# Two residual layers with token mixing and product-key expert retrieval

A Trainium2 kernel in raw Bass, and a series of changes to it. Each change is traced through the code, then its result is given.

The sync engine streams weight tiles through the four slots of `w_raw`; the scalar engine makes a high part, the GPSIMD engine a low part, and the tensor engine multiplies both by split operands in `project`. In each layer's expert phase, 128 tiles of `u{l}` are projected, evacuated with Gelu into `act_ring` and stored to `act_dram`, while the vector engine selects experts. One-hot matmuls then build gates in `ps[2]` and `ps[3]`; the scalar engine copies them into the two halves of `gate_st`, which overlays `shared`, and stores each half to `gate_dram`. Afterwards `load_products` reads both DRAM buffers back, and `accumulate` multiplies their products by the `v{l}` tiles into all eight banks. Only semaphores order the engines: `g_mm` and `g_ev` guard the gate banks, `g_st` and `act_st` count 16 for each store, and `evac` counts evacuated tiles.

## The inputs

The reference program's inputs, by name, type and shape:

~~~text
x: float32 [1, 512, 1024]
c: float32 [1, 1024]
mod_w: float32 [2, 1024, 6144]
mod_b: float32 [2, 6144]
norm1_g: float32 [2, 1024]
norm2_g: float32 [2, 1024]
ev_w_in: float32 [1, 1024, 2048]
ev_conv_w: float32 [1, 31, 512]
ev_conv_b: float32 [1, 512]
ev_cln_g: float32 [1, 512]
ev_cln_b: float32 [1, 512]
ev_gln_g: float32 [1, 512]
ev_gln_b: float32 [1, 512]
ev_ws: float32 [1, 4, 128, 128]
ev_bs: float32 [1, 4, 128]
ev_w_out: float32 [1, 1024, 1024]
od_w_in: float32 [1, 1024, 3072]
od_conv_w: float32 [1, 3, 1024]
od_w_out: float32 [1, 1024, 1024]
pk_wq: float32 [2, 1024, 2048]
pk_subkeys: float32 [2, 2, 128, 128]
pk_u: float32 [2, 16384, 1024]
pk_v: float32 [2, 16384, 1024]
final_g: float32 [1024]
~~~

## The kernel

This version passes the check below. Parts that the changes do not touch are left out, as marked.

~~~python
from contextlib import ExitStack
import numpy as np
import concourse.bass as bass
from concourse import mybir
F32 = mybir.dt.float32
F32R = mybir.dt.float32r
BF16 = mybir.dt.bfloat16
U32 = mybir.dt.uint32
I32 = mybir.dt.int32
ALU = mybir.AluOpType
ACT = mybir.ActivationFunctionType
AX_X = mybir.AxisListType.X
P = 128
D = 1024
KC = D // P
T = 512
EPS = 1e-6
AC = 512 // P
TAPS = 31
HEADS = 8
TOPK = 16
NK = 128
TB = T // P
LOWEST = -3.0e38
MOD_TILES = 2 * 6 * KC
EV_IN, EV_OUT, OD_IN, OD_OUT = 16, KC, 3 * KC, KC
Q_TILES, EXPERT_TILES = 2 * HEADS, NK
BASE = {}
EVAC = {}
# ... lines 30 to 36 left out
TILES = _g
RING = 4
assert all(b % RING == 0 for b in BASE.values()) and MOD_TILES % RING == 0
TILES_PER_BLOCK = 12
GROUP = 8
HALF = 64
TAIL_TILES = EXPERT_TILES - TB * TILES_PER_BLOCK - T // GROUP
ROWS = [(a, TOPK // (a + 1)) for a in range(TOPK // 2)]
OFFS = np.cumsum([0] + [n for _, n in ROWS]).tolist()
NCAND = OFFS[-1] + TOPK // 2
COLS = {}
# ... lines 48 to 53 left out
NCOLS = _c
def build(nc, stream, mod_stream, x_in, cols_in, sk_in, ws_in, bs_in, out, act_dram, gate_dram):
    with ExitStack() as ctx:
        def sb(name, shape, dt=F32):
            return ctx.enter_context(nc.sbuf_tensor(name, shape, dt))
        def sem(name):
            return ctx.enter_context(nc.semaphore(name))
        ps = [ctx.enter_context(nc.psum_tensor(f"bank{i}", [P, 512], F32)) for i in range(8)]
# ... lines 62 to 67 left out
        shared = sb("shared", [P, 16384])
        oh_i = sb("oh_i", [P, 2, GROUP, NK], BF16)
        oh_j = sb("oh_j", [P, 2, GROUP, 3, NK], BF16)
        act_ring = sb("act_ring", [P, RING, T])
        i_t = sb("i_t", [P, T])
# ... lines 73 to 104 left out
        def part(at, *dims):
            n = int(np.prod(dims))
            v = shared[:, at:at + n]
            if len(dims) == 2:
                return v.rearrange("p (a b) -> p a b", a=dims[0])
            if len(dims) == 3:
                return v.rearrange("p (a b c) -> p a b c", a=dims[0], b=dims[1])
            return v
        sq = part(0, KC, T)
        PAD = TAPS - 1
# ... lines 115 to 127 left out
        pick = part(4096, TOPK, NCAND)
        scores = part(8192, TB, 2 * HEADS, NK)
        gate_st = part(0, 2, NK, HALF)
        g_ring = part(0, RING, T)
        prod = part(2048, 2, T)
# ... lines 133 to 136 left out
        g_ld = [sem(f"g_ld{i}") for i in range(RING)]
        g_st = [sem(f"g_st{i}") for i in range(2)]
        names = ("inputs consts mod_done c_ready mod_ready hi_ready lo_ready tile_done evac hh_ready hl_ready "
                 "x_ready sq_ready ssum var_ready sd_ready t_ready glu_done act_chain dve_chain pool_chain "
                 "ln_mm ln_sqd ln_var ln_sd ln_t ln_out v_tr v_tok_ready mixed mixed_read bout "
                 "top_step out_ready stored sc_mm sc_ev topk exp_in exp_out tr_mm tr_read "
                 "oh_ready g_mm g_ev p_ready ph_ready pl_ready z_free").split()
        S = {n: sem(n) for n in names}
        def col(name, i):
            return cols[:, COLS[name] + i:COLS[name] + i + 1]
        def modc(l, which, k):
            i = l * 6 * KC + which * KC + k
            return mod[:, i:i + 1]
        block = ctx.enter_context(nc.Block())
        @block.sync
        def _(sp):
            sp.dma_start(cols[:], cols_in).then_inc(S["inputs"], 16)
            sp.dma_start(sk[:], sk_in).then_inc(S["inputs"], 16)
            sp.dma_start(ws[:], ws_in).then_inc(S["inputs"], 16)
            sp.dma_start(bs[:], bs_in).then_inc(S["inputs"], 16)
            sp.dma_start(x[:], x_in).then_inc(S["inputs"], 16)
            def load_mod(grp, s, wait):
                if wait:
                    sp.wait_ge(S["mod_done"], grp * RING + s - RING + 1)
                sp.dma_start(w_raw[:, s, :], mod_stream[grp * RING + s]).then_inc(ld[s], 16)
            for s in range(RING):
                load_mod(0, s, False)
            with sp.Fori(1, MOD_TILES // RING) as i:
                for s in range(RING):
                    load_mod(i, s, True)
            def load(grp, s):
                sp.wait_ge(S["hi_ready"], grp * RING + s - RING + 1)
                sp.wait_ge(S["lo_ready"], grp * RING + s - RING + 1)
                sp.dma_start(w_raw[:, s, :], stream[grp * RING + s]).then_inc(ld[s], 16)
            for s in range(RING):
                sp.wait_ge(S["mod_done"], MOD_TILES - RING + s + 1)
                sp.dma_start(w_raw[:, s, :], stream[s]).then_inc(ld[s], 16)
            at = 1
            for l in range(2):
                first = BASE[f"v{l}"] // RING
                with sp.Fori(at, first) as i:
                    for s in range(RING):
                        load(i, s)
                def load_products(j4, s):
                    sp.dma_start(act_ring[:, s, :], act_dram[j4 * RING + s]).then_inc(act_ld[s], 16)
                    sp.dma_start(g_ring[:, s, :].rearrange("p (b t) -> p b t", t=HALF),
                                 gate_dram[:, :, j4 * RING + s, :].rearrange("b p t -> p b t")
                                 ).then_inc(g_ld[s], 16)
                for s in range(RING):
                    load(first, s)
                for r in range(RING):
                    sp.wait_ge(act_st[r], 16 * (l + 1) * EXPERT_TILES // RING)
                for r in range(2):
                    sp.wait_ge(g_st[r], 16 * ((l + 1) * T // HALF // 2 + 1))
                for s in range(RING):
                    load_products(0, s)
                with sp.Fori(1, EXPERT_TILES // RING) as i:
                    for s in range(RING):
                        load(i + first, s)
                        sp.wait_ge(S["p_ready"], i * RING + (l * EXPERT_TILES + s - RING + 1))
                        load_products(i, s)
                at = first + EXPERT_TILES // RING
            for k in range(KC):
                sp.wait_ge(S["out_ready"], k + 1)
                sp.dma_start(out[:, k, :], sq[:, k, :]).then_inc(S["stored"], 16)
            sp.wait_ge(S["stored"], 16 * KC)
        @block.gpsimd
        def _(pool):
            nc.gpsimd.memset(ones[:], 1.0)
            nc.gpsimd.iota(iota_i[:], [[1, P]], base=0, channel_multiplier=0)
            nc.gpsimd.memset(ident[:], 0.0).then_inc(S["pool_chain"], 1)
            pool.wait_ge(S["pool_chain"], 1)
            nc.gpsimd.affine_select(out=ident[:], in_=ident[:], compare_op=ALU.not_equal, fill=1.0, base=0,
                                    pattern=[[-1, P]], channel_multiplier=1)
            pool.wait_ge(S["inputs"], 80)
            nc.gpsimd.affine_select(out=ws[:], in_=ws[:], compare_op=ALU.is_ge, fill=0.0, base=0,
                                    pattern=[[0, AC], [1, P]], channel_multiplier=-1).then_inc(S["consts"], 1)
            with pool.Fori(0, TILES // RING) as i:
                for s in range(RING):
                    pool.wait_ge(S["hi_ready"], i * RING + s + 1)
                    nc.gpsimd.tensor_tensor(w_lo[:, s % 2, :], w_raw[:, s, :], w_hi[:, s % 2, :].bitcast(F32),
                                            ALU.subtract).then_inc(S["lo_ready"], 1)
        @block.scalar
        def _(act):
            chain = [0]
            def link(ins):
                chain[0] += 1
                ins.then_inc(S["act_chain"], 1)
                act.wait_ge(S["act_chain"], chain[0])
            def make_hi(grp, s, first=False):
                grp, s = grp + s // RING, s % RING
                act.wait_ge(ld[s], (grp + MOD_TILES // RING) * 16 + 16)
                if not first:
                    act.wait_ge(S["tile_done"], grp * RING + s - 1)
                nc.scalar.activation(w_hi[:, s % 2, :], w_raw[:, s, :], ACT.Copy).then_inc(S["hi_ready"], 1)
            def evacuate(grp, s, dst, func, bank, **kw):
                act.wait_ge(S["tile_done"], grp * RING + s + 1)
                nc.scalar.activation(dst, ps[bank][:], func, **kw).then_inc(S["evac"], 1)
            def step(g, dst, func, **kw):
                evacuate(g // RING, g % RING, dst, func, g % 2, **kw)
                make_hi(g // RING, g % RING + 2)
            def norm_act(n, shift):
                act.wait_ge(S["x_ready"], XR[n])
                for k in range(KC):
                    nc.scalar.activation(sq[:, k, :], x[:, k, :], ACT.Square).then_inc(S["sq_ready"], 1)
                act.wait_ge(S["var_ready"], n + 1)
                nc.scalar.activation(stat[:, 1, :], stat[:, 0, :], ACT.Sqrt).then_inc(S["sd_ready"], 1)
                if shift is None:
                    return
                for k in range(KC):
                    act.wait_ge(S["t_ready"], n * KC + k + 1)
                    nc.scalar.activation(h_hi[:, k, :], sq[:, k, :], ACT.Identity, bias=shift(k)
                                         ).then_inc(S["hh_ready"], 1)
            def ln_act(m, src, finish):
                act.wait_ge(S["ln_t"], 2 * m + 1)
                for c in range(AC):
                    ins = nc.scalar.activation(ln_sq[:, c, :], src[:, c, :], ACT.Square)
                ins.then_inc(S["ln_sqd"], 1)
                act.wait_ge(S["ln_var"], m + 1)
                nc.scalar.activation(stat[:, 1, :], stat[:, 0, :], ACT.Sqrt).then_inc(S["ln_sd"], 1)
                act.wait_ge(S["ln_t"], 2 * m + 2)
                finish()
            def residual_act(name, l):
                base = BASE[name]
                for k in range(KC):
                    if k >= 2:
                        act.wait_ge(S["x_ready"], XR[{"ev_out": 0, "od_out": 2}[name]] + k - 1)
                    step(base + k, z[:, k % 2, :], ACT.Identity, scale=modc(l, 2, k))
            def peer_act(l):
                base = BASE[f"q{l}"]
                for i in range(Q_TILES):
                    step(base + i, q[:, i, :], ACT.Copy)
                for grp in range(TB * 4):
                    act.wait_ge(S["sc_mm"], l * TB * 4 + grp + 1)
                    nc.scalar.copy(scores[:, grp // 4, 4 * (grp % 4):4 * (grp % 4) + 4, :],
                                   ps[2 + grp % 2][:].rearrange("p (a b) -> p a b", a=4)
                                   ).then_inc(S["sc_ev"], 1)
                first = BASE[f"u{l}"] // RING
                def expert_step(grp, s):
                    rounds = grp + l * EXPERT_TILES // RING
                    if not (isinstance(grp, int) and grp == 0 and l == 0):
                        act.wait_ge(act_st[s], rounds * 16)
                    evacuate(grp + first, s, act_ring[:, s, :], ACT.Gelu, s % 2)
                    make_hi(grp + first, s + 2)
                    act.wait_ge(S["evac"], EVAC[f"u{l}"] + grp * RING + s + 1)
                    act.dma_start(act_dram[grp * RING + s], act_ring[:, s, :]).then_inc(act_st[s], 16)
                per = TILES_PER_BLOCK // RING
                def block_steps(b, skip=0):
                    for r in range(skip, per):
                        if r == per - 1:
                            act.wait_ge(S["exp_in"], l * TB + b + 1)
                            nc.scalar.activation(gate[:], best_v[:], ACT.Exp).then_inc(S["exp_out"], 1)
                        for s in range(RING):
                            expert_step(b * per + r, s)
                for s in range(RING):
                    expert_step(0, s)
                block_steps(0, 1)
                with act.Fori(1, TB) as b:
                    block_steps(b)
                at = TB * per
                with act.Fori(0, TB) as b:
                    for half in range(2):
                        act.wait_ge(g_st[half], b * 16 + (l * TB + 1) * 16)
                        with act.Fori(0, HALF // GROUP // RING) as r:
                            for s in range(RING):
                                expert_step(b * 4 + half * 2 + r + at, s)
                                for w in range(2):
                                    act.wait_ge(S["g_mm"], b * 32 + r * 8 + (l * 2 * T // GROUP + half * 16 + 2 * s + w + 1))
                                    nc.scalar.copy(
                                        gate_st[:, half, :, bass.ds(r * (RING * GROUP) + (s * GROUP + 4 * w), 4)]
                                        .rearrange("p j t -> p t j"),
                                        ps[2 + w][:].rearrange("p (t j) -> p t j", t=4)).then_inc(S["g_ev"], 1)
                        act.wait_ge(S["g_ev"], b * 32 + (l * 2 * T // GROUP + half * 16 + 16 + 2))
                        act.dma_start(gate_dram[b * 2 + half], gate_st[:, half, :, :]).then_inc(g_st[half], 16)
                at += T // GROUP // RING
                with act.Fori(at, EXPERT_TILES // RING) as i:
                    for s in range(RING):
                        expert_step(i, s)
                first = BASE[f"v{l}"] // RING
                def prod_hi(grp, s, head=False):
                    grp, s = grp + s // RING, s % RING
                    act.wait_ge(S["p_ready"], grp * RING + (l * EXPERT_TILES + s + 1))
                    if not head:
                        act.wait_ge(S["tile_done"], (grp + first) * RING + s - 1)
                    nc.scalar.activation(h_hi[:, s % 2, :], prod[:, s % 2, :], ACT.Copy).then_inc(S["ph_ready"], 1)
                prod_hi(0, 0, True)
                last = EXPERT_TILES // RING - 1
                with act.Fori(0, last) as i:
                    for s in range(RING):
                        prod_hi(i, s + 1)
                        make_hi(i + first, s + 2)
                for s in range(RING):
                    if s < RING - 1:
                        prod_hi(last, s + 1)
                    if (last + first) * RING + s + 2 < TILES:
                        make_hi(last + first, s + 2)
            for half in range(2):
                act.sem_inc(g_st[half], 16)
            act.sem_inc(S["g_ev"], 2)
            act.wait_ge(S["inputs"], 80)
            nc.scalar.activation(c_act[:], cols[:, COLS["c"]:COLS["c"] + KC], ACT.Silu).then_inc(S["c_ready"], 1)
            make_hi(0, 0, True)
            make_hi(0, 1, True)
            act.wait_ge(S["mod_ready"], 1)
            norm_act(0, lambda k: modc(0, 0, k))
            for c in range(AC):
                if c >= 2:
                    act.wait_ge(S["glu_done"], c - 1)
                step(2 * c, z[:, 2 * (c % 2), :], ACT.Copy)
                step(2 * c + 1, z[:, 2 * (c % 2) + 1, :], ACT.Sigmoid)
            for c in range(AC):
                step(8 + c, v_c[:, c, :], ACT.Gelu)
            for c in range(AC):
                step(12 + c, u_c[:, c, :], ACT.Gelu)
            def finish_v():
                for c in range(AC):
                    nc.scalar.activation(v_c[:, c, :], v_c[:, c, :], ACT.Identity, bias=col("gln_b", c)
                                         ).then_inc(S["ln_out"], 1)
                for c in range(AC):
                    act.wait_ge(S["v_tr"], c + 1)
                    nc.scalar.copy(v_tok[:, c, :], ps[2 + c % 2][:]).then_inc(S["v_tok_ready"], 1)
            def finish_a():
                for c in range(AC):
                    ins = nc.scalar.activation(conv[:, c, :], conv[:, c, :], ACT.Silu, bias=col("cln_b", c))
                link(ins)
                for c in range(AC):
                    nc.scalar.activation(h_hi[:, c, :], conv[:, c, :], ACT.Copy).then_inc(S["hh_ready"], 1)
                for c in range(AC):
                    act.wait_ge(S["bout"], c + 1)
                    nc.scalar.activation(h_hi[:, AC + c, :], u_c[:, c, :], ACT.Copy).then_inc(S["hh_ready"], 1)
            ln_act(0, v_c, finish_v)
            ln_act(1, conv, finish_a)
            residual_act("ev_out", 0)
            norm_act(1, lambda k: modc(0, 3, k))
            peer_act(0)
            norm_act(2, lambda k: modc(1, 0, k))
            for c in range(KC):
                g = BASE["od_in"] + 3 * c
                if c >= 1:
                    act.wait_ge(S["z_free"], c)
                for w in range(3):
                    evacuate((g + w) // RING, (g + w) % RING, zc[:, w, :], ACT.Copy, (g + w) % 2)
                    make_hi((g + w) // RING, (g + w) % RING + 2)
            for c in range(KC):
                act.wait_ge(S["z_free"], c + 1)
                nc.scalar.activation(h_hi[:, c, :], y_c[:, c, :], ACT.Copy).then_inc(S["hh_ready"], 1)
            residual_act("od_out", 1)
            norm_act(3, lambda k: modc(1, 3, k))
            peer_act(1)
            norm_act(4, None)
        @block.vector
        def _(dve):
            chain = [0]
            def link(ins, plus=0):
                chain[0] += 1
                ins.then_inc(S["dve_chain"], 1)
                dve.wait_ge(S["dve_chain"], plus + chain[0])
            V = nc.vector
            def inverse_root():
                link(V.reciprocal(stat[:, 2, :], stat[:, 1, :]))
                link(V.tensor_tensor(stat[:, 3, :], stat[:, 2, :], stat[:, 2, :], ALU.mult))
                link(V.tensor_tensor(stat[:, 3, :], stat[:, 3, :], stat[:, 0, :], ALU.mult))
                link(V.tensor_scalar(stat[:, 3, :], stat[:, 3, :], -0.5, 1.5, ALU.mult, ALU.add))
                link(V.tensor_tensor(stat[:, 2, :], stat[:, 2, :], stat[:, 3, :], ALU.mult))
            def norm_dve(n, gain_col, shift):
# ... lines 402 to 405 left out
                for k in range(KC):
                    ins = V.scalar_tensor_tensor(out=sq[:, k, :], in0=x[:, k, :], scalar=gain_col(k),
                                                 in1=stat[:, 2, :], op0=ALU.mult, op1=ALU.mult)
                    ins.then_inc(S["t_ready"] if shift else S["out_ready"], 1)
                if not shift:
                    return
# ... lines 412 to 431 left out
            def residual_dve(name):
                for k in range(KC):
                    dve.wait_ge(S["evac"], EVAC[name] + k + 1)
                    V.tensor_tensor(x[:, k, :], x[:, k, :], z[:, k % 2, :], ALU.add).then_inc(S["x_ready"], 1)
            def peer_dve(l):
                LINKS = 20
                base = chain[0]
                with dve.Fori(0, TB) as b:
                    plus = b * LINKS
                    def chained(ins):
                        link(ins, plus)
                    def then_top(ins):
                        link(ins, plus)
                        dve.sem_inc(S["top_step"], 1)
                    dve.wait_ge(S["sc_ev"], b * 4 + (l * TB * 4 + 4))
                    if True:
                        dve.wait_ge(S["sc_ev"], (l + 1) * TB * 4)
                    then_top(V.tensor_copy(work[:], scores[:, bass.ds(b, 1), :, :].rearrange("p o a b -> p (o a) b")))
                    for hp in range(2 * HEADS):
# ... lines 451 to 490 left out
                    for h in range(HEADS):
                        V.tensor_tensor(pick[:], best_f[:, h, :].unsqueeze(2).to_broadcast([P, TOPK, NCAND]),
                                        iota_f[:, 0:NCAND].unsqueeze(1).to_broadcast([P, TOPK, NCAND]),
                                        ALU.is_equal).then_inc(S["topk"], 1)
                        dve.wait_ge(S["topk"], b * 24 + (l * TB * 24 + 3 * h + 1))
                        V.tensor_tensor(pick[:], pick[:], code[:, h, :].unsqueeze(1).to_broadcast([P, TOPK, NCAND]),
                                        ALU.mult).then_inc(S["topk"], 1)
                        dve.wait_ge(S["topk"], b * 24 + (l * TB * 24 + 3 * h + 2))
                        V.tensor_reduce(best_e[:, h, :], pick[:], AX_X, ALU.add).then_inc(S["topk"], 1)
                        dve.wait_ge(S["topk"], b * 24 + (l * TB * 24 + 3 * h + 3))
                    chained(V.tensor_copy(expert[:], best_e[:].rearrange("p h k -> p (h k)")))
                    V.tensor_scalar(expert_i[:], expert[:], 7, None, ALU.logical_shift_right)
                    chained(V.tensor_scalar(expert_j[:], expert[:], NK - 1, None, ALU.bitwise_and))
                    V.tensor_copy(i_f[:], expert_i[:])
                    chained(V.tensor_copy(j_f[:], expert_j[:]))
                    dve.wait_ge(S["exp_out"], b + (l * TB + 1))
                    chained(V.tensor_reduce(gate_z[:], gate[:], AX_X, ALU.add))
                    chained(V.reciprocal(gate_z[:], gate_z[:]))
                    V.tensor_tensor(gate[:], gate[:], gate_z[:].unsqueeze(2).to_broadcast([P, HEADS, TOPK]),
                                    ALU.mult).then_inc(S["tr_read"], 1)
                    dve.wait_ge(S["tr_mm"], b + (l * TB + 1))
                    V.tensor_copy(i_t[:, bass.ds(b * P, P)], ps[4][:, 0:P])
                    V.tensor_copy(j_t[:, bass.ds(b * P, P)], ps[4][:, P:2 * P])
                    chained(V.tensor_copy(gate_t[:, 2, bass.ds(b * P, P)], ps[4][:, 2 * P:3 * P]))
                    assert chain[0] - base == LINKS, chain[0] - base
                chain[0] = base + TB * LINKS
                for part_no in range(2):
                    link(V.tensor_copy(gate_bf[:], gate_t[:, 2, :]))
                    link(V.tensor_copy(gate_t[:, part_no, :], gate_bf[:]))
                    link(V.tensor_tensor(gate_t[:, 2, :], gate_t[:, 2, :], gate_t[:, part_no, :], ALU.subtract))
                groups = l * T // GROUP
                def one_hots(r, s, head):
                    if not head:
                        dve.wait_ge(S["g_mm"], r * 4 + (2 * (groups + s) - 2))
                    for n in range(GROUP):
                        t = bass.ds(r * (2 * GROUP) + (s * GROUP + n), 1)
                        V.tensor_scalar(oh_i[:, s, n, :], iota_bf[:], i_t[:, t], None, ALU.is_equal)
                        for w in range(3):
                            ins = V.tensor_scalar(oh_j[:, s, n, w, :], iota_bf[:], j_t[:, t], gate_t[:, w, t],
                                                  ALU.is_equal, ALU.mult)
                    ins.then_inc(S["oh_ready"], 1)
                for s in range(2):
                    one_hots(0, s, l == 0)
                with dve.Fori(1, T // GROUP // 2) as r:
                    for s in range(2):
                        one_hots(r, s, False)
                first = BASE[f"v{l}"]
                def gated(grp, s, head=False):
                    grp, s = grp + s // RING, s % RING
                    dve.wait_ge(act_ld[s], grp * 16 + (l * EXPERT_TILES // RING + 1) * 16)
                    dve.wait_ge(g_ld[s], grp * 16 + (l * EXPERT_TILES // RING + 1) * 16)
                    if not head:
                        dve.wait_ge(S["pl_ready"], grp * RING + (l * EXPERT_TILES + s - 1))
                    V.tensor_tensor(prod[:, s % 2, :], act_ring[:, s, :], g_ring[:, s, :], ALU.mult
                                    ).then_inc(S["p_ready"], 1)
                def prod_lo(grp, s):
                    dve.wait_ge(S["ph_ready"], grp * RING + (l * EXPERT_TILES + s + 1))
                    V.tensor_tensor(h_lo[:, s % 2, :], prod[:, s % 2, :], h_hi[:, s % 2, :].bitcast(F32),
                                    ALU.subtract).then_inc(S["pl_ready"], 1)
# ... lines 550 to 609 left out
            for c in range(KC):
                dve.wait_ge(S["hh_ready"], KC + c + 1)
                src = conv[:, c, :] if c < AC else u_c[:, c - AC, :]
                V.tensor_tensor(h_lo[:, c, :], src, h_hi[:, c, :].bitcast(F32), ALU.subtract
                                ).then_inc(S["hl_ready"], 1)
# ... lines 615 to 640 left out
        def _(pe):
            MM = nc.tensor.matmul
            def operands_ready(grp, s):
                pe.wait_ge(S["hi_ready"], grp * RING + s + 1)
                pe.wait_ge(S["lo_ready"], grp * RING + s + 1)
            def project(grp, s, banked):
                operands_ready(grp, s)
                if banked is not None:
                    pe.wait_ge(S["evac"], banked - 1)
                o = ps[s % 2][:]
                for k in range(KC):
                    hi = w_hi[:, s % 2, k * P:(k + 1) * P]
                    lo = w_lo[:, s % 2, k * P:(k + 1) * P]
                    MM(o, hi, h_hi[:, k, :], start=(k == 0), stop=False)
                    MM(o, hi, h_lo[:, k, :], start=False, stop=False)
                    ins = MM(o, lo, h_hi[:, k, :], start=False, stop=(k == KC - 1))
                ins.then_inc(S["tile_done"], 1)
            def projections(name, n):
                g, b = BASE[name] // RING, EVAC[name]
                if b == 0:
                    for s in range(RING):
                        project(g, s, None if s < 2 else s)
                    g, b, n = g + 1, b + RING, n - RING
                with pe.Fori(0, n // RING) as i:
                    for s in range(RING):
                        project(i + g, s, i * RING + (b + s))
            def operand_built(r):
                pe.wait_ge(S["hh_ready"], (r + 1) * KC)
                pe.wait_ge(S["hl_ready"], (r + 1) * KC)
            def sum_squares(n):
                for k in range(KC):
                    pe.wait_ge(S["sq_ready"], n * KC + k + 1)
                    ins = MM(ps[5][:], ones[:], sq[:, k, :], start=(k == 0), stop=(k == KC - 1))
                ins.then_inc(S["ssum"], 1)
            def ln_sums(m, src):
                for c in range(AC):
                    ins = MM(ps[4][:], ones[:], src[:, c, :], start=(c == 0), stop=(c == AC - 1))
                ins.then_inc(S["ln_mm"], 1)
                pe.wait_ge(S["ln_sqd"], m + 1)
                for c in range(AC):
                    ins = MM(ps[4][:], ones[:], ln_sq[:, c, :], start=(c == 0), stop=(c == AC - 1))
                ins.then_inc(S["ln_mm"], 1)
            def peer_pe(l):
                projections(f"q{l}", Q_TILES)
                pe.wait_ge(S["evac"], EVAC[f"u{l}"])
                for grp in range(TB * 4):
                    b = grp // 4
                    if grp >= 2:
                        pe.wait_ge(S["sc_ev"], l * TB * 4 + grp - 1)
                    for w in range(4):
                        hp = 4 * (grp % 4) + w
                        ins = MM(ps[2 + grp % 2][:, w * NK:(w + 1) * NK], q[:, hp, b * P:(b + 1) * P],
                                 sk[:, l, hp % 2, :], start=True, stop=True)
                    ins.then_inc(S["sc_mm"], 1)
                first, banked = BASE[f"u{l}"] // RING, EVAC[f"u{l}"]
                per = TILES_PER_BLOCK // RING
                with pe.Fori(0, TB) as b:
                    with pe.Fori(0, per) as r:
                        for s in range(RING):
                            project(b * per + r + first, s, b * TILES_PER_BLOCK + r * RING + (banked + s))
                    pe.wait_ge(S["tr_read"], b + (l * TB + 1))
                    nc.tensor.transpose(ps[4][:, 0:P], i_f[:], ident[:])
                    nc.tensor.transpose(ps[4][:, P:2 * P], j_f[:], ident[:])
                    nc.tensor.transpose(ps[4][:, 2 * P:3 * P], gate[:].rearrange("p h k -> p (h k)"), ident[:]
                                        ).then_inc(S["tr_mm"], 1)
                at = TB * per
                groups = l * T // GROUP
                with pe.Fori(0, T // GROUP // RING) as r:
                    for s in range(RING):
                        project(r + (at + first), s, r * RING + (banked + at * RING + s))
                        pe.wait_ge(S["oh_ready"], r * RING + (groups + s + 1))
                        for w in range(2):
                            pe.wait_ge(S["g_ev"], r * 8 + (2 * groups + 2 * s + w + 1))
                            for n in range(4):
                                for p3 in range(3):
                                    ins = MM(ps[2 + w][:, n * NK:(n + 1) * NK], oh_i[:, s % 2, 4 * w + n, :],
                                             oh_j[:, s % 2, 4 * w + n, p3, :], start=(p3 == 0), stop=(p3 == 2))
                            ins.then_inc(S["g_mm"], 1)
                at += T // GROUP // RING
                with pe.Fori(0, EXPERT_TILES // RING - at) as i:
                    for s in range(RING):
                        project(i + (at + first), s, i * RING + (banked + at * RING + s))
                first = BASE[f"v{l}"] // RING
                pe.wait_ge(S["evac"], banked + EXPERT_TILES)
                pe.wait_ge(S["g_ev"], (l + 1) * 2 * T // GROUP + 2)
                def accumulate(grp, s, start, stop):
                    operands_ready(grp + first, s)
                    pe.wait_ge(S["ph_ready"], grp * RING + (l * EXPERT_TILES + s + 1))
                    pe.wait_ge(S["pl_ready"], grp * RING + (l * EXPERT_TILES + s + 1))
                    for k in range(KC):
                        hi = w_hi[:, s % 2, k * P:(k + 1) * P]
                        lo = w_lo[:, s % 2, k * P:(k + 1) * P]
                        MM(ps[k][:], hi, h_hi[:, s % 2, :], start=start, stop=False)
                        MM(ps[k][:], hi, h_lo[:, s % 2, :], start=False, stop=False)
                        ins = MM(ps[k][:], lo, h_hi[:, s % 2, :], start=False, stop=stop)
                    ins.then_inc(S["tile_done"], 1)
                last = EXPERT_TILES // RING - 1
                for s in range(RING):
                    accumulate(0, s, s == 0, False)
                with pe.Fori(1, last) as i:
                    for s in range(RING):
                        accumulate(i, s, False, False)
                for s in range(RING):
                    accumulate(last, s, False, s == RING - 1)
            pe.wait_ge(S["c_ready"], 1)
            with pe.Fori(0, MOD_TILES // RING) as i:
                for s in range(RING):
                    pe.wait_ge(ld[s], i * 16 + 16)
                    for k in range(KC):
                        ins = MM(ps[4][:, bass.ds(i * RING + s, 1)], w_raw[:, s, k * P:(k + 1) * P],
                                 c_act[:, k:k + 1], start=(k == 0), stop=(k == KC - 1))
                    ins.then_inc(S["mod_done"], 1)
            pe.wait_ge(S["consts"], 1)
            sum_squares(0)
            operand_built(0)
            projections("ev_in", EV_IN)
            pe.wait_ge(S["evac"], EV_IN)
            ln_sums(0, v_c)
            for c in range(AC):
                pe.wait_ge(S["ln_out"], c + 1)
                if c >= 2:
                    pe.wait_ge(S["v_tok_ready"], c - 1)
                for n in range(T // P):
                    ins = nc.tensor.transpose(ps[2 + c % 2][:, n * P:(n + 1) * P], v_c[:, c, n * P:(n + 1) * P],
                                              ident[:])
                ins.then_inc(S["v_tr"], 1)
            ln_sums(1, conv)
            for c in range(AC):
                pe.wait_ge(S["v_tok_ready"], c + 1)
                if c >= 2:
                    pe.wait_ge(S["mixed_read"], c - 1)
                for n in range(T // P):
                    ins = MM(ps[6 + c % 2][:, n * P:(n + 1) * P], v_tok[:, c, n * P:(n + 1) * P], ws[:, c, :],
                             start=True, stop=True)
                ins.then_inc(S["mixed"], 1)
# ... lines 776 to 789 left out
XR = [0, KC, 2 * KC, 3 * KC, 4 * KC]
HR = [0, 2 * KC, 3 * KC, 5 * KC, 6 * KC]
def kernel(**inputs):
# ... lines 793 to 795 left out
    def tiles(w, order=None):
        t = w.reshape(KC, P, -1, P).transpose(2, 1, 0, 3)
        return t if order is None else t[order]
    ev_order = [i for c in range(AC) for i in (c, AC + c)] + [3 * AC + c for c in range(AC)] \
        + [2 * AC + c for c in range(AC)]
    od_order = [i for c in range(KC) for i in (KC + c, 2 * KC + c, c)]
    parts = []
    for l in range(2):
        if l == 0:
            parts += [tiles(a["ev_w_in"][0], ev_order), tiles(a["ev_w_out"][0])]
        else:
            parts += [tiles(a["od_w_in"][0], od_order), tiles(a["od_w_out"][0])]
        parts.append(tiles(a["pk_wq"][l]))
# ... lines 809 to 817 left out
    def columns(v):
        return v.reshape(-1, P).T
# ... lines 820 to 836 left out
    args = {n: nc.dram_tensor(n, v.shape, mybir.dt.from_np(v.dtype), kind="ExternalInput").ap()
            for n, v in arrays.items()}
    out = nc.dram_tensor("out", [P, KC, T], F32, kind="ExternalOutput").ap()
    act_dram = nc.dram_tensor("act_dram", [EXPERT_TILES, P, T], F32).ap()
    gate_dram = nc.dram_tensor("gate_dram", [T // HALF, P, NK, HALF], F32).ap()
# ... lines 842 to 846 left out
~~~

## The check

Each version is built for the chip and then run in the instruction-level simulator with its race detector on. The run must end, and the outputs must be finite and agree with the reference within bounds. A version can fail by a data race (a PSUM bank conflict among them), a semaphore race, a deadlock, NaN or inf, wrong values, a read of memory that it has not written, or a refusal by the build. The simulator fills memory that was never written with NaN and refuses most reads of bytes that still belong to an earlier tile.

## Change 1, to the kernel above

~~~diff
--- before.py
+++ after.py
@@ -187,7 +187,7 @@
                 for r in range(RING):
                     sp.wait_ge(act_st[r], 16 * (l + 1) * EXPERT_TILES // RING)
                 for r in range(2):
-                    sp.wait_ge(g_st[r], 16 * ((l + 1) * T // HALF // 2 + 1))
+                    sp.wait_ge(g_st[r], 16 * (l + 1) * T // HALF // 2)
                 for s in range(RING):
                     load_products(0, s)
                 with sp.Fori(1, EXPERT_TILES // RING) as i:
@@ -296,7 +296,10 @@
                 at = TB * per
                 with act.Fori(0, TB) as b:
                     for half in range(2):
-                        act.wait_ge(g_st[half], b * 16 + (l * TB + 1) * 16)
+                        if l:
+                            act.wait_ge(g_st[half], (b + l * TB) * 16)
+                        else:
+                            act.wait_ge(g_st[half], b * 16)
                         with act.Fori(0, HALF // GROUP // RING) as r:
                             for s in range(RING):
                                 expert_step(b * 4 + half * 2 + r + at, s)
@@ -306,7 +309,7 @@
                                         gate_st[:, half, :, bass.ds(r * (RING * GROUP) + (s * GROUP + 4 * w), 4)]
                                         .rearrange("p j t -> p t j"),
                                         ps[2 + w][:].rearrange("p (t j) -> p t j", t=4)).then_inc(S["g_ev"], 1)
-                        act.wait_ge(S["g_ev"], b * 32 + (l * 2 * T // GROUP + half * 16 + 16 + 2))
+                        act.wait_ge(S["g_ev"], b * 32 + (l * 2 * T // GROUP + half * 16 + 16))
                         act.dma_start(gate_dram[b * 2 + half], gate_st[:, half, :, :]).then_inc(g_st[half], 16)
                 at += T // GROUP // RING
                 with act.Fori(at, EXPERT_TILES // RING) as i:
@@ -330,9 +333,6 @@
                         prod_hi(last, s + 1)
                     if (last + first) * RING + s + 2 < TILES:
                         make_hi(last + first, s + 2)
-            for half in range(2):
-                act.sem_inc(g_st[half], 16)
-            act.sem_inc(S["g_ev"], 2)
             act.wait_ge(S["inputs"], 80)
             nc.scalar.activation(c_act[:], cols[:, COLS["c"]:COLS["c"] + KC], ACT.Silu).then_inc(S["c_ready"], 1)
             make_hi(0, 0, True)
@@ -710,7 +710,10 @@
                         project(r + (at + first), s, r * RING + (banked + at * RING + s))
                         pe.wait_ge(S["oh_ready"], r * RING + (groups + s + 1))
                         for w in range(2):
-                            pe.wait_ge(S["g_ev"], r * 8 + (2 * groups + 2 * s + w + 1))
+                            if l == 0:
+                                pe.wait_ge(S["g_ev"], r * 8 + 2 * s + w - 1) if s else pe.wait_ge(S["g_ev"], r * 8)
+                            else:
+                                pe.wait_ge(S["g_ev"], r * 8 + (2 * groups + 2 * s + w - 1))
                             for n in range(4):
                                 for p3 in range(3):
                                     ins = MM(ps[2 + w][:, n * NK:(n + 1) * NK], oh_i[:, s % 2, 4 * w + n, :],
@@ -722,7 +725,7 @@
                         project(i + (at + first), s, i * RING + (banked + at * RING + s))
                 first = BASE[f"v{l}"] // RING
                 pe.wait_ge(S["evac"], banked + EXPERT_TILES)
-                pe.wait_ge(S["g_ev"], (l + 1) * 2 * T // GROUP + 2)
+                pe.wait_ge(S["g_ev"], (l + 1) * 2 * T // GROUP)
                 def accumulate(grp, s, start, stop):
                     operands_ready(grp + first, s)
                     pe.wait_ge(S["ph_ready"], grp * RING + (l * EXPERT_TILES + s + 1))
~~~

The change removes the initial increments of g_st and g_ev on the scalar engine and lowers the waits on both semaphores to match, with separate forms for the first layer. Two things are to be checked: whether each g_ev wait in peer_pe can be met and holds writes to ps[2 + w] until its previous copy finishes, and whether the g_st waits cover every store of gate_st before its bytes are reused.

Each layer of `peer_pe` runs 16 trips of `r`, four of `s` and two of `w`: 128 matmul groups, alternating between `ps[2]` and `ps[3]`, and 128 copies that raise `g_ev`. Number a layer-0 group n = 8r + 2s + w. The wait is n - 1, except that it is n for `s` = `w` = 0; layer 1, numbered the same way, awaits n - 1 + 128 throughout, where 128 is the count that layer 0 leaves. Every awaited copy needs only tiles and groups issued earlier, so each wait can be met. The scalar queue is strict FIFO (the Trainium skill, "PSUM — Partial Sum Buffer"), so n - 1 includes copy n - 2, the bank's previous reader. Before `accumulate`, 128(l + 1) is every copy.

Each half of `gate_st` is stored four times per layer, adding 16 each time. At trip `b` the scalar engine awaits 16b, or 16(b + 4) in layer 1: all earlier stores of that half. The `g_ev` wait before each store covers all copies so far. The sync engine awaits 64(l + 1), every store, before `g_ring` loads reuse those bytes.

Verdict: it passes the check.

Result: the version passed the check.

## Change 2, to the kernel above

~~~diff
--- before.py
+++ after.py
@@ -722,7 +722,7 @@
                         project(i + (at + first), s, i * RING + (banked + at * RING + s))
                 first = BASE[f"v{l}"] // RING
                 pe.wait_ge(S["evac"], banked + EXPERT_TILES)
-                pe.wait_ge(S["g_ev"], (l + 1) * 2 * T // GROUP + 2)
+                pe.wait_ge(S["g_ev"], (l + 1) * 2 * T // GROUP)
                 def accumulate(grp, s, start, stop):
                     operands_ready(grp + first, s)
                     pe.wait_ge(S["ph_ready"], grp * RING + (l * EXPERT_TILES + s + 1))
~~~

The change lowers by 2 the g_ev count that peer_pe awaits before accumulate and keeps the scalar engine's initial increment of 2. Two things are to be checked: whether the last copies from ps[2] and ps[3] into gate_st finish before accumulate writes those banks, and whether the evac and ph_ready increments that the tensor engine awaits come after those copies in the scalar engine's order.

`g_ev` starts at 2, so the new wait in `peer_pe` passes at 128(l + 1) with as many as two copies unfinished, one from `ps[2]` and one from `ps[3]`. On the scalar engine, the last gate store (b = 3, half = 1) stands behind `act.wait_ge(S["g_ev"], b * 32 + (l * 2 * T // GROUP + half * 16 + 16 + 2))`. Its value is 128l + 130: the initial 2 and every copy through this layer. Nothing after that line runs on the scalar engine before the last two copies have finished.

The 128 evacuations split into 48 before the copies, 64 among the copies and 16 in `with act.Fori(at, EXPERT_TILES // RING) as i:`, which follows that wait. `expert_step` counts its own evacuation as `EVAC[f"u{l}"] + grp * RING + s + 1`, so `pe.wait_ge(S["evac"], banked + EXPERT_TILES)` needs the last of those 16. `ph_ready` is raised for this layer by `prod_hi`, later still. `accumulate` therefore first writes both banks after their last copies.

Verdict: it passes the check.

Result: the version passed the check.

## Change 3, on top of change 1

~~~diff
--- before.py
+++ after.py
@@ -296,10 +296,7 @@
                 at = TB * per
                 with act.Fori(0, TB) as b:
                     for half in range(2):
-                        if l:
-                            act.wait_ge(g_st[half], (b + l * TB) * 16)
-                        else:
-                            act.wait_ge(g_st[half], b * 16)
+                        act.wait_ge(g_st[half], b * 16 + (l * TB + 1) * 16)
                         with act.Fori(0, HALF // GROUP // RING) as r:
                             for s in range(RING):
                                 expert_step(b * 4 + half * 2 + r + at, s)
~~~

The change replaces the two-branch g_st[half] wait ahead of each gate_st refill with a single wait for (b + l * TB + 1) * 16. Two things are to be checked: whether the increments issued before each such wait suffice to bring g_st[half] to the awaited value, and whether each half of gate_st is rewritten only after its previous store to gate_dram has completed.

In the version it starts from, the only line that raises `g_st` is `act.dma_start(gate_dram[b * 2 + half], gate_st[:, half, :, :]).then_inc(g_st[half], 16)`. With `l`, `b` and `half` all 0, the new wait asks for 0 + (0 + 1) * 16 = 16 while `g_st[0]` is 0. The store that would supply those 16 stands below the wait in the same trip of the same engine, behind 16 copies and their `g_ev` wait. The scalar engine stops there.

For the rewriting of a half, trip `b` has b + 4l earlier stores, but the wait demands b + 4l + 1. No half can be rewritten too early, because the awaited count includes the store that the trip has yet to issue.

The other engines then run dry. The tensor engine does the two groups of tile 48, whose `g_ev` waits are 0, projects tile 49 and awaits `g_ev` of 1, which only a copy below the scalar wait can give. Sync and GPSIMD await further `hi_ready` increments, which the scalar engine's later `make_hi` calls would supply. The circle is closed.

Verdict: it deadlocks.

Result: the version deadlocked.

~~~text
DeadlockException: Deadlock detected!
simulate(): machine quiescent with 30 timeline(s) still parked — deadlock:
  core 0 I-1275: parked on SemWait { wait: SyncWait { sync_type: semaphore, id: 116, ant_name: Some("g_st0"), wait_mode: sem_ge_reg, wait_value: None, wait_reg: Some("Activation_tmp_1271") }, receive_overhead_ns: 4 }
  core 0 I-144: parked on SemWait { wait: SyncWait { sync_type: semaphore, id: 123, ant_name: Some("hi_ready"), wait_mode: sem_ge_reg, wait_value: None, wait_reg: Some("SP_tmp_141") }, receive_overhead_ns: 0 }
  core 0 I-530: parked on SemWait { wait: SyncWait { sync_type: semaphore, id: 123, ant_name: Some("hi_ready"), wait_mode: sem_ge_reg, wait_value: None, wait_reg: Some("Pool_tmp_527") }, receive_overhead_ns: 35 }
[cut]
~~~

## Change 4, to the kernel above

~~~diff
--- before.py
+++ after.py
@@ -187,7 +187,7 @@
                 for r in range(RING):
                     sp.wait_ge(act_st[r], 16 * (l + 1) * EXPERT_TILES // RING)
                 for r in range(2):
-                    sp.wait_ge(g_st[r], 16 * ((l + 1) * T // HALF // 2 + 1))
+                    sp.wait_ge(g_st[r], 16 * (l + 1) * T // HALF // 2)
                 for s in range(RING):
                     load_products(0, s)
                 with sp.Fori(1, EXPERT_TILES // RING) as i:
~~~

The change lowers by 16 the g_st[r] value that the sync engine awaits before load_products and keeps the scalar engine's initial increment of 16. Two things are to be checked: whether every gate_dram store of the layer has landed before load_products reads gate_dram, and whether the stores have finished reading gate_st before the g_ring loads write the bytes of shared that both occupy.

`g_st[r]` receives an initial 16 and then 16 for each of four stores per half and layer. The new value, 64(l + 1), therefore leaves the b = 3 store of each half uncounted. Just above stands `sp.wait_ge(act_st[r], 16 * (l + 1) * EXPERT_TILES // RING)`, 512(l + 1), which is all 32(l + 1) stores of each `act_ring` slot. The last of these come from the tail loop, issued on the scalar queue after both b = 3 gate stores. Both kinds of store span 128 partitions, so each uses all 16 DMA engines. The Trainium skill, "DMA: Bandwidth & Descriptors", states that an engine consumes a ring in order and that its semaphore increment lands only after that engine's earlier writes. The full `act_st` counts thus show that every gate store has landed.

`g_ring` takes columns 0 to 2047 of `shared`, inside half 0 of `gate_st`, columns 0 to 8191. A store whose writes have landed has finished reading its source, and the sync engine issues the `g_ring` loads only after these waits.

Verdict: it passes the check.

Result: the version passed the check.

## Change 5, to the kernel above

~~~diff
--- before.py
+++ after.py
@@ -296,7 +296,10 @@
                 at = TB * per
                 with act.Fori(0, TB) as b:
                     for half in range(2):
-                        act.wait_ge(g_st[half], b * 16 + (l * TB + 1) * 16)
+                        if l:
+                            act.wait_ge(g_st[half], (b + l * TB) * 16)
+                        else:
+                            act.wait_ge(g_st[half], b * 16)
                         with act.Fori(0, HALF // GROUP // RING) as r:
                             for s in range(RING):
                                 expert_step(b * 4 + half * 2 + r + at, s)
~~~

The change lowers by 16 the g_st[half] value that the scalar engine awaits before each refill of gate_st and keeps its initial increment of 16. Two things are to be checked: whether the previous store from a half of gate_st has completed before nc.scalar.copy rewrites that half, and whether the sync engine's g_st[r] wait still covers every gate_dram store before load_products reads them.

`g_st[half]` starts at 16, so a wait for 16b in layer 0, or 16(b + 4) in layer 1, leaves the half's most recent store uncounted. Between that store and the refill, the scalar engine runs at least eight `expert_step` calls: those of the other half, or the tail. The first four issue `act_dram` stores behind the gate store; the next four execute `act.wait_ge(act_st[s], rounds * 16)`, a count equal to every earlier store of the slot, those four included. All these stores span 128 partitions and use all 16 DMA engines. By the Trainium skill, "DMA: Bandwidth & Descriptors", an engine's increment lands only after its earlier writes, so the gate store has completed before `nc.scalar.copy` rewrites its half.

The sync engine still awaits `16 * ((l + 1) * T // HALF // 2 + 1)`: 80 in layer 0 and 144 in layer 1. Minus the initial 16, that is 4 and 8 stores of each half, the full totals. `load_products` follows both waits, so it reads only landed data.

Verdict: it passes the check.

Result: the version passed the check.
